# A change to a kernel

A Trainium2 kernel in Tile. Each change is traced through the code before it is run; then its result is given, and at the end why.

## The inputs

From the reference program:

~~~python
D_MODEL = 1024
BATCH = 1
SEQ = 1024
DEPTH = 1
MEM_LEN = 256
SSM_WIDTH = D_MODEL // 2
SSM_GROUP = 16
SSM_GROUPS = SSM_WIDTH // SSM_GROUP
SSM_STATE = 64
SSM_LOG_STEP_MIN = math.log(1e-3)
SSM_LOG_STEP_MAX = math.log(1e-1)
GLA_WIDTH = D_MODEL - SSM_WIDTH
GLA_HEADS = 4
GLA_DV = GLA_WIDTH // GLA_HEADS
GLA_DK = GLA_DV // 2
GLA_KEY_WIDTH = GLA_HEADS * GLA_DK
GLA_GATE_RANK = 16
GLA_TAU = 16.0
GLA_CHUNK = 16
MIX_WIDTH = SSM_WIDTH + GLA_WIDTH
IN_COLS = SSM_WIDTH + 2 * GLA_KEY_WIDTH + 2 * GLA_WIDTH + GLA_GATE_RANK
MEM_HEADS = 4
MEM_HEAD_DIM = D_MODEL // MEM_HEADS
D_FF = 4 * D_MODEL
DN_ALPHA = (2.0 * DEPTH) ** 0.25
DN_BETA = (8.0 * DEPTH) ** -0.25
LN_EPS = 1e-5
kernel_name = "hybrid_s5_gla_memxattn_deepnorm"
~~~

The reference program's inputs, by name, type and shape:

~~~text
x: float32 [1, 1024, 1024]
mem: float32 [1, 256, 1024]
emb_ln_g: float32 [1024]
emb_ln_b: float32 [1024]
mem_ln_g: float32 [1024]
mem_ln_b: float32 [1024]
w_in: float32 [1, 1024, 2064]
ssm_lam_re: float32 [1, 32, 64]
ssm_lam_im: float32 [1, 32, 64]
ssm_log_step: float32 [1, 32]
ssm_b_re: float32 [1, 32, 64, 16]
ssm_b_im: float32 [1, 32, 64, 16]
ssm_c_re: float32 [1, 32, 16, 64]
ssm_c_im: float32 [1, 32, 16, 64]
ssm_d: float32 [1, 32, 16]
w_glu: float32 [1, 512, 512]
b_glu: float32 [1, 512]
w_gate_up: float32 [1, 16, 256]
b_gate: float32 [1, 256]
gla_norm_g: float32 [1, 512]
w_out: float32 [1, 1024, 1024]
ln1_g: float32 [1, 1024]
ln1_b: float32 [1, 1024]
w_mq: float32 [1, 1024, 1024]
w_mkv: float32 [1, 1024, 2048]
w_mo: float32 [1, 1024, 1024]
ln2_g: float32 [1, 1024]
ln2_b: float32 [1, 1024]
w_ff1: float32 [1, 1024, 4096]
w_ff2: float32 [1, 4096, 1024]
ln3_g: float32 [1, 1024]
ln3_b: float32 [1, 1024]
~~~

## The kernel

This version passes the check below. Parts that the changes do not touch are left out, as marked.

~~~python
from contextlib import ExitStack
import concourse.bass as bass
import concourse.tile as tile
from concourse import mybir
from concourse._compat import with_exitstack
F32 = mybir.dt.float32
F32R = mybir.dt.float32r
I32 = mybir.dt.int32
U8 = mybir.dt.uint8
AF = mybir.ActivationFunctionType
ALU = mybir.AluOpType
AX = mybir.AxisListType
PSUM = bass.MemoryType.PSUM
DRAM = bass.MemoryType.DRAM
P = 128
D = 1024
SEQ = 1024
NT = SEQ // P
MEM = 256
NG = 32
NJ = NG // 2
SH = 16
T = 8
EPS = 1e-5
ALPHA = 2.0 ** 0.25
TAU = 16.0
LEVELS = (1, 2, 4, 8, 16, 32, 64)
MAGIC = 12582912.0
# ... lines 29 to 37 left out
):
    nc = tc.nc
    V = nc.vector
    A = nc.scalar
    G = nc.gpsimd
    PE = nc.tensor
    x, mem, out = x[0], mem[0], out[0]
    w_in, w_glu, w_gate_up, w_out = w_in[0], w_glu[0], w_gate_up[0], w_out[0]
    w_mq, w_mkv, w_mo, w_ff1, w_ff2 = w_mq[0], w_mkv[0], w_mo[0], w_ff1[0], w_ff2[0]
    dram = ctx.enter_context(tc.tile_pool(name="dram", bufs=1, space=DRAM))
    h0_d = dram.tile([SEQ, D], F32, name="h0_d")
    v_d = dram.tile([SEQ, 512], F32, name="v_d")
    sr_d = dram.tile([SEQ, 512], F32, name="sr_d")
    a_d = dram.tile([D, D], F32, name="a_d")
    vw_d = dram.tile([D, D], F32, name="vw_d")
    glr_d = dram.tile([32, SEQ], F32, name="glr_d")
    taps_d = dram.tile([NJ // 2, SH, 2, 2, 2 * P], F32, name="taps_d")
    const = ctx.enter_context(tc.tile_pool(name="const", bufs=1))
    small = ctx.enter_context(tc.tile_pool(name="small", bufs=4))
    rowp = ctx.enter_context(tc.tile_pool(name="rowp", bufs=1))
    rawp = ctx.enter_context(tc.tile_pool(name="rawp", bufs=4))
    wp = ctx.enter_context(tc.tile_pool(name="wp", bufs=5))
    arena = ctx.enter_context(tc.tile_pool(name="arena", bufs=9))
    stage = ctx.enter_context(tc.tile_pool(name="stage", bufs=2))
    psp = ctx.enter_context(tc.tile_pool(name="psp", bufs=2, space=PSUM))
    def slot(name, shape, dtype=F32):
        return arena.tile(shape, dtype, tag="s", name=name)
    def bank(tag="d", shape=(P, 512)):
        return psp.tile(list(shape), F32, tag=tag, bufs={"d": 3, "s": 3, "g": 2}[tag], name="ps_" + tag)
    def ts(e, o, i, s1, s2=None, op0=ALU.mult, op1=None):
        if s2 is None:
            e.tensor_scalar(out=o, in0=i, scalar1=s1, scalar2=None, op0=op0)
        else:
            e.tensor_scalar(out=o, in0=i, scalar1=s1, scalar2=s2, op0=op0, op1=op1)
    def tt(e, o, a, b, op):
        e.tensor_tensor(out=o, in0=a, in1=b, op=op)
    def stt(e, o, a, s, b, op0, op1):
        e.scalar_tensor_tensor(out=o, in0=a, scalar=s, in1=b, op0=op0, op1=op1)
    def act(o, i, f=AF.Copy, **kw):
        A.activation(out=o, in_=i, func=f, **kw)
    def split(hi, lo, src, scale=None, e=nc.vector):
        if scale is None:
            act(hi, src)
            tt(e, lo, src, hi.bitcast(F32), ALU.subtract)
        else:
            act(hi, src, scale=scale)
            stt(V, lo, src, scale, hi.bitcast(F32), ALU.mult, ALU.subtract)
    P3 = ((0, 0), (0, 1), (1, 0))
    def mm3(o, lhs, rhs, first, last):
        for n, (i, j) in enumerate(P3):
            PE.matmul(o, lhs(i), rhs(j), start=first and n == 0, stop=last and n == 2)
    def rsqrt(e, y, v, t):
        ts(e, y.bitcast(I32), v.bitcast(I32), -0.5, 1597463007.0, ALU.mult, ALU.add)
        for _ in range(3):
            stt(e, t, y, -0.5, y, ALU.mult, ALU.mult)
            tt(e, t, t, v, ALU.mult)
            stt(e, y, t, 1.5, y, ALU.add, ALU.mult)
    def rsqrt1(y, v, eps, t):
        vh, w = t[:, 0:1], t[:, 1:2]
        ts(V, vh, v, eps, -0.5, ALU.add, ALU.mult)
        ts(V, y.bitcast(I32), vh.bitcast(I32), -0.5, 1597463007.0 - 2.0 ** 30 - 2.0 ** 22, ALU.mult, ALU.add)
        for _ in range(3):
            stt(V, w, y, vh, y, ALU.mult, ALU.mult)
            stt(V, y, w, 1.5, y, ALU.add, ALU.mult)
    ident = const.tile([P, P], F32, name="ident")
    G.memset(ident, 0.0)
    G.affine_select(out=ident, in_=ident, compare_op=ALU.not_equal, fill=1.0, base=0,
                    pattern=[[-1, P]], channel_multiplier=1)
    def weight(src, shape, e=nc.vector):
        raw = rawp.tile(shape, F32, tag="raw", name="raw")
        nc.sync.dma_start(out=raw, in_=src)
        hl = wp.tile([P, 2] + list(shape[1:]), F32R, tag="w", name="hl")
        split(hl[:, 0], hl[:, 1], raw, e=e)
        return hl
    def wcols(src, k0, c0):
        return weight(src[k0 * P:(k0 + 2) * P, c0:c0 + 512].rearrange("(k p) n -> p k n", p=P), [P, 2, 512])
    def ln_rows(g, b):
        r = rowp.tile([P, 2, D], F32, tag="row", name="row")
        for i, v in enumerate((g, b)):
            if len(v.shape) == 1:
                v = v.rearrange("(o n) -> o n", o=1)
            nc.sync.dma_start(out=r[:, i, :], in_=v.to_broadcast([P, D]))
        return r
    def layer_norm(xt, rows):
        st = small.tile([P, 2, 6], F32, tag="st", name="st")
        mv = small.tile([P, 2], F32, tag="mv", name="mv")
        tq = small.tile([P, 3], F32, tag="tq", name="tq")
        for i in range(2):
            V.bn_stats(out=st[:, i, :], in_=xt[:, i * 512:(i + 1) * 512])
        V.bn_aggr(out=mv, in_=st)
        rsqrt1(tq[:, 0:1], mv[:, 1:2], EPS, tq[:, 1:3])
        stt(V, xt, xt, mv[:, 0:1], rows[:, 0, :], ALU.subtract, ALU.mult)
        lo_, hi_ = slice(0, 512), slice(512, D)
        stt(V, xt[:, lo_], xt[:, lo_], tq[:, 0:1], rows[:, 1, lo_], ALU.mult, ALU.add)
        act(xt[:, hi_], xt[:, hi_], scale=tq[:, 0:1])
        tt(G, xt[:, hi_], xt[:, hi_], rows[:, 1, hi_], ALU.add)
    def transposes(src_ap, dst):
        for b in range(2):
            pt = bank("s", (P, 4, P))
            for j in range(4):
                PE.transpose(pt[:, j, :], src_ap(4 * b + j), ident)
            hi, lo = dst(b)
            split(hi, lo, pt)
# ... lines 141 to 152 left out
    def h0(k, hl):
        return h0T[k // 4][hl][:, k % 4, :]
    def mem_proj(c0):
        ws = [weight(w_mkv[kk * 512:(kk + 1) * 512, c0:c0 + 256].rearrange("(k p) n -> p k n", p=P), [P, 4, 256], G)
              for kk in range(2)]
        ps = bank("d", (P, 2, MEM))
        for dk in range(2):
            for k in range(8):
                mm3(ps[:, dk, :], lambda i: ws[k // 4][:, i, k % 4, dk * P:(dk + 1) * P],
                    lambda j: mnT[:, j, k, :], k == 0, k == 7)
        o = stage.tile([P, 2, 2, MEM], F32R, tag="kv", bufs=1, name="kvT")
        split(o[:, 0], o[:, 1], ps)
        return o
    def mem_head(h, tag="d"):
        kT = mem_proj(h * 256)
        for ch in range(2):
            raw = rawp.tile([P, 4, 256], F32, tag="raw", name="wq")
            nc.sync.dma_start(out=raw, in_=w_mq[ch * 512:(ch + 1) * 512, h * 256:(h + 1) * 256]
                              .rearrange("(k p) n -> p k n", p=P))
            wq = wp.tile([P, 2, 2, 512], F32R, tag="w", name="wqT")
            for dk in range(2):
                ps = bank(tag, (P, 4, P))
                for ck in range(4):
                    PE.transpose(ps[:, ck, :], raw[:, ck, dk * P:(dk + 1) * P], ident)
                split(wq[:, 0, dk, :], wq[:, 1, dk, :], ps.rearrange("p a c -> p (a c)"))
            for c2 in range(2):
                ps = bank("d", (P, 2, MEM))
                for c in range(2):
                    ck = c2 * 2 + c
                    for dk in range(2):
                        mm3(ps[:, c, :], lambda i: wq[:, i, dk, ck * P:(ck + 1) * P],
                            lambda j: kT[:, j, dk, :], dk == 0, dk == 1)
                st = stage.tile([P, 2, MEM], F32, tag="rt", bufs=2, name="ast")
                act(st, ps)
                r0 = ch * 512 + c2 * 256
                nc.sync.dma_start(out=a_d[r0:r0 + 256, h * 256:(h + 1) * 256].rearrange("(c p) m -> p c m", p=P),
                                  in_=st)
        vT = mem_proj(D + h * 256)
        for n in range(2):
            wo = weight(w_mo[h * 256:(h + 1) * 256, n * 512:(n + 1) * 512].rearrange("(k p) n -> p k n", p=P),
                        [P, 2, 512], G)
            for mt in range(2):
                ps = bank()
                for dk in range(2):
                    mm3(ps, lambda i: vT[:, i, dk, mt * P:(mt + 1) * P], lambda j: wo[:, j, dk, :],
                        dk == 0, dk == 1)
                st = stage.tile([P, 512], F32, tag="rt", bufs=2, name="vst")
                act(st, ps)
                r0 = h * 256 + mt * P
                nc.sync.dma_start(out=vw_d[r0:r0 + P, n * 512:(n + 1) * 512], in_=st)
    mem_head(0, "g")
    def z_block(w, tok, t, epi):
        po = bank()
        for k in range(8):
            mm3(po, lambda i: tok(h0(k, i), t), lambda j: w[k // 2][:, j, k % 2, :], k == 0, k == 7)
        epi(t, po)
    def z_tm(w, tok, epi):
        for t in range(NT):
            z_block(w, tok, t, epi)
    def tok_block(ap, t):
        return ap[:, t * P:(t + 1) * P]
    def tok_stride(ap, t):
        return ap.rearrange("p (c t) -> p t c", t=T)[:, t, :]
    rows = ln_rows(emb_ln_g, emb_ln_b)
    wr = [wcols(w_in, 2 * kp, 1536) for kp in range(4)]
    xs = [slot("xs0", [P, 4, D])]
    h0T = [[slot(f"h0T{kh}{hl}", [P, 4, SEQ], F32R) for hl in range(2)] for kh in range(2)]
    U = slot("U", [P, NG, T, SH])
    ng = U.rearrange("p g t h -> p (g t h)")[:, 0:512]
    nc.sync.dma_start(out=ng, in_=gla_norm_g.to_broadcast([P, 512]))
    ts(G, ng, ng, 0.5)
    xs.append(slot("xs1", [P, 4, D]))
    def r_epi(t, po):
        th_ = stage.tile([P, 512], F32, tag="rt", bufs=2, name="rt")
        act(th_, po, AF.Tanh, scale=0.5)
        stt(V, th_, th_, 1.0, po, ALU.add, ALU.mult)
        tt(G, th_, th_, ng, ALU.mult)
        nc.sync.dma_start(out=sr_d[t * P:(t + 1) * P, :], in_=th_)
    def embed(tk):
        xt = xs[tk // 4][:, tk % 4, :]
        nc.sync.dma_start(out=xt, in_=x[tk * P:(tk + 1) * P, :])
        layer_norm(xt, rows)
        nc.sync.dma_start(out=h0_d[tk * P:(tk + 1) * P, :], in_=xt)
        transposes(lambda k: xt[:, k * P:(k + 1) * P],
                   lambda b: tuple(h0T[b][hl][:, :, tk * P:(tk + 1) * P] for hl in range(2)))
    for tk in range(NT):
        embed(tk)
        if tk:
            z_block(wr, tok_block, tk - 1, r_epi)
    z_block(wr, tok_block, NT - 1, r_epi)
    wu = [wcols(w_in, 2 * kp, 0) for kp in range(4)]
    z_tm(wu, tok_stride, lambda t, po: act(U[:, :, t, :], po.rearrange("c (g h) -> c g h", h=SH)))
    qk = slot("qk", [P, 4, SEQ])
    G.memset(qk[:, 0, 0:1], 0.0)
    mask = const.tile([P, 9, 64], U8, name="mask")
    prm_s = slot("prm", [P, 4096])
    mk = prm_s[:, 1792:1792 + 5 * P].rearrange("p (a t) -> p a t", a=5)
    ii, jj, xf, gt, ge = (mk[:, i, :] for i in range(5))
    ii, jj = ii.bitcast(I32), jj.bitcast(I32)
    G.iota(ii, pattern=[[1, P]], base=0, channel_multiplier=0)
    G.iota(jj, pattern=[[0, P]], base=0, channel_multiplier=1)
    tt(V, gt, ii, jj, ALU.is_gt)
    tt(V, ii, ii, jj, ALU.bitwise_xor)
    tt(V, xf, ii, gt, ALU.mult)
    def right(ap, s, two):
        return ap.rearrange("p (n w s) -> p n w s", w=2, s=s)[:, :, two, :]
    for li, s in enumerate(LEVELS):
        ts(V, ge, xf, float(s), op0=ALU.is_ge)
        stt(V, mask[:, li, :].rearrange("p (n s) -> p n s", s=s), right(xf, s, 1), float(2 * s),
            right(ge, s, 1), ALU.is_lt, ALU.mult)
    for two in range(2):
        V.tensor_copy(mask[:, 7 + two, :].rearrange("p (n s) -> p n s", s=1), right(ident, 1, two))
    par = rowp.tile([P, 2176], F32, tag="row", name="par")
    par_n = [0]
    def keep(*dims):
        n = 1
        for d in dims:
            n *= d
        o = par_n[0]
        par_n[0] += n
        names = "abcd"[:len(dims)]
        return par[:, o:o + n].rearrange("p (" + " ".join(names) + ") -> p " + " ".join(names),
                                         **dict(zip(names, dims)))
    scr = prm_s[:, 0:1024].rearrange("p (a j) -> p a j", j=NJ)
    scr_n = [0]
    def pt(n=1):
        i = scr_n[0]
        scr_n[0] += n
        return scr[:, i, :] if n == 1 else scr[:, i:i + n, :]
    e = V
    pm = stage.tile([P, P], F32, tag="cn", name="pm")
    lst = const.tile([P, 2], F32, name="lst")
# ... lines 285 to 288 left out
    G.tensor_copy(out=pm[64:80, :].rearrange("j (g p) -> j g p", g=2),
                  in_=lst[64:80, :].unsqueeze(2).to_broadcast([16, 2, 64]))
# ... lines 291 to 294 left out
    lr, li, ls = prm[:, 0, :], prm[:, 2, :], prm[:, 4, :]
    C2 = keep(2, NJ, SH)
    cps = bank("g", (P, 4, P))
    for ri, c in enumerate((ssm_c_re, ssm_c_im)):
        for jh in range(2):
            cn = stage.tile([P, P], F32, tag="cn", name="cn")
# ... lines 301 to 312 left out
    def exp_parts(z):
        zc, n, r, em, sc, kk = etmp
        ex, ex1 = pt(), pt()
        ts(e, zc, z, 88.0, -90.0, ALU.min, ALU.max)
        ts(e, n, zc, LOG2E, MAGIC, ALU.mult, ALU.add)
        ts(e, n, n, MAGIC, op0=ALU.subtract)
# ... lines 319 to 328 left out
        return ex, ex1
    def cmul(e, o_re, o_im, a_re, a_im, b_re, b_im, t):
        tt(e, o_re, a_re, b_re, ALU.mult)
        tt(e, t, a_im, b_im, ALU.mult)
        tt(e, o_re, o_re, t, ALU.subtract)
        tt(e, o_im, a_re, b_im, ALU.mult)
        tt(e, t, a_im, b_re, ALU.mult)
        tt(e, o_im, o_im, t, ALU.add)
# ... lines 337 to 343 left out
    ts(e, kk, kk, MAGIC, op0=ALU.subtract)
# ... lines 345 to 356 left out
    stt(e, sn, sn, 1.0, hh, ALU.add, ALU.mult)
    ts(e, cs, x2, 1.0 / f[16])
    for i, sg in ((14, -1), (12, 1), (10, -1), (8, 1), (6, -1), (4, 1), (2, -1)):
        stt(e, cs, cs, sg / f[i], x2, ALU.add, ALU.mult)
    ts(e, cs, cs, 1.0, op0=ALU.add)
    stt(e, cm1, sn, -2.0, sn, ALU.mult, ALU.mult)
    stt(e, sn, sn, 2.0, cs, ALU.mult, ALU.mult)
    ts(e, cs, cm1, 1.0, op0=ALU.add)
    e = G
    pw = keep(2, 9, NJ)
    tw = pt(4)
    G.memset(pw[:, 0, 0, :], 1.0)
# ... lines 369 to 401 left out
    nre, den, fre, fim = (pt() for _ in range(4))
# ... lines 403 to 414 left out
    tt(e, hh, nre, li, ALU.mult)
    tt(e, fim, fim, hh, ALU.subtract)
    tt(e, fim, fim, den, ALU.mult)
    Bb = keep(2, NJ, SH)
    b2 = prm_s[:, 1024:1792].rearrange("p (r j h) -> p r j h", r=3, j=NJ)
    for ri, b in enumerate((ssm_b_re, ssm_b_im)):
        nc.sync.dma_start(out=b2[:, ri], in_=b[0].rearrange("(j g) p h -> (g p) j h", g=2))
    cmul(e, Bb[:, 0], Bb[:, 1], b2[:, 0], b2[:, 1], fre.unsqueeze(2).to_broadcast([P, NJ, SH]),
         fim.unsqueeze(2).to_broadcast([P, NJ, SH]), b2[:, 2])
    NB = 2
    Ub = U.rearrange("c g t h -> c (g t h)").rearrange("c (b t f) -> c b t f", b=NJ // NB, t=T)
    class Batch:
        def __init__(self, bt):
            sa = slot("s5", [P, 4096])
            def region(o, pat, **kw):
                n = 1
                for v in kw.values():
                    n *= v
                return sa[:, o:o + n].rearrange(pat, **kw)
# ... lines 434 to 447 left out
        uT, Mt, Wt, wtmp, Sz, rot, rs, Vt, tmp, tmp9, Bz = (getattr(s, n_) for n_ in
            ('uT', 'Mt', 'Wt', 'wtmp', 'Sz', 'rot', 'rs', 'Vt', 'tmp', 'tmp9', 'Bz'))
# ... lines 450 to 498 left out
        uT, Mt, Wt, wtmp, Sz, rot, rs, Vt, tmp, tmp9, Bz = (getattr(s, n_) for n_ in
            ('uT', 'Mt', 'Wt', 'wtmp', 'Sz', 'rot', 'rs', 'Vt', 'tmp', 'tmp9', 'Bz'))
# ... lines 501 to 542 left out
        act(gl1, gl1, AF.Tanh, scale=0.7978845608028654)
        uo = Ub[:, bt].rearrange("c t (g h) -> c g t h", h=SH)
        ts(V, gl1, gl1, 1.0, op0=ALU.add)
# ... lines 546 to 555 left out
        for th in range(2):
# ... lines 557 to 561 left out
    wg_raw = stage.tile([P, 8, 16], F32, tag="cn", name="wg_raw")
    nc.sync.dma_start(out=wg_raw, in_=w_in[:, 2048:2064].rearrange("(k p) n -> p k n", p=P))
    wg = wp.tile([P, 8, 32], F32R, tag="w", name="wg")
    split(wg[:, :, 0:16], wg[:, :, 16:32], wg_raw)
    for th in range(2):
        po = bank()
# ... lines 568 to 571 left out
        gst = stage.tile([32, 512], F32, tag="rt", bufs=2, name="gst")
# ... lines 573 to 575 left out
    def v_epi(t, po):
        vs = stage.tile([P, 512], F32, tag="rt", bufs=2, name="vs")
        act(vs, po)
        nc.sync.dma_start(out=v_d[t * P:(t + 1) * P, :], in_=vs)
    z_tm(wv, tok_block, v_epi)
    g1 = slot("g1", [P, 4096])
    g2 = slot("g2", [P, 4096])
    g3 = slot("g3", [P, 4096])
    Y = [None, slot("Y1", [P, 4, SEQ])]
    Pc = g1[:, 0:2048].rearrange("p (a t) -> p a t", a=2)
    glr, wup = g2[:, 0:SEQ], g2[:, SEQ:SEQ + 256]
    bgate = const.tile([P, 2], F32, name="bgate")
    nc.sync.dma_start(out=bgate, in_=b_gate.rearrange("o (t p) -> p (o t)", p=P))
    G.memset(g2[:, 0:SEQ + 256], 0.0)
    nc.sync.dma_start(out=glr[0:32, :], in_=glr_d)
    for r in range(2):
        nc.sync.dma_start(out=wup[16 * r:16 * r + 16, :], in_=w_gate_up)
    for a in range(2):
        for th in range(2):
            po = bank()
            PE.matmul(po, wup[:, a * P:(a + 1) * P], glr[:, th * 512:(th + 1) * 512], start=True, stop=True)
            t1 = g1[:, 2048 + a * 1024 + th * 512:][:, 0:512]
            act(t1, po, AF.Abs, bias=bgate[:, a:a + 1])
            act(t1, t1, AF.Exp, scale=-1.0)
            ts(V, Pc[:, a, th * 512:(th + 1) * 512], po, bgate[:, a:a + 1], 0.0, ALU.add, ALU.min)
    for a in range(2):
        t1 = g1[:, 2048 + a * 1024:][:, 0:1024]
        act(t1, t1, AF.Ln, bias=1.0)
        tt(V, Pc[:, a, :], Pc[:, a, :], t1, ALU.subtract)
    y1f = Y[1].rearrange("p k t -> p (k t)")
    rw = rowp.tile([P, 2048], F32, tag="row", name="rw")
    def half(ap, *dims):
        return ap.rearrange("p (a t) -> p a t", a=2)
    EX = [[half(z) for z in (g1[:, 2048:3072], g3[:, 0:1024])], [half(y1f[:, z:z + 1024]) for z in (0, 1024)]]
    XR = [[z.rearrange("p (a h t) -> p a h t", a=2, h=2) for z in zs]
          for zs in ((g2[:, 0:1024], g2[:, 1024:2048]), (y1f[:, 2048:3072], y1f[:, 3072:4096]))]
    Rc = [half(z) for z in (g1[:, 3072:4096], rw[:, 0:1024])]
    Am = [z.rearrange("p (c h t) -> p c h t", c=4, h=4) for z in (g2[:, 2048:4096], g3[:, 2048:4096])]
    Sz = g3[:, 1024:1536].rearrange("p (a h v) -> p a h v", a=2, h=2)
    ktm_ = [g3[:, z:z + 256] for z in (1536, 1792)]
    on_ = [rw[:, z:z + 512] for z in (1024, 1536)]
    G.memset(g2[:, 0:2048], 0.0)
    G.memset(y1f[:, 2048:4096], 0.0)
    for hb in range(2):
        G.memset(Rc[hb], 0.0)
        G.memset(Am[hb], 0.0)
    G.memset(Sz, 0.0)
    nx = [0, 0]
    def pick(ap, s, two):
        return ap.rearrange("p a (n w s) -> p a n w s", w=2, s=s)[:, :, :, two, :]
    def parts(hb):
        t0 = hb * 512
        return qk[:, 0:2, t0:t0 + 512], qk[:, 2:4, t0:t0 + 512], Pc[:, :, t0:t0 + 512], Rc[hb]
    def scores(hb, stat, xr, mi, s, two):
        for cp in range(2):
            ps = bank("g", (P, 2, 4, 64))
            for c in range(2):
                cc = 2 * cp + c
                for a in range(2):
                    PE.matmul(ps[:, c, 2 * a:2 * a + 2, :], stat[:, a, cc * P:(cc + 1) * P],
                              xr[:, a, :, cc * 64:(cc + 1) * 64], start=True, stop=True)
            o = Am[hb][:, 2 * cp:2 * cp + 2].rearrange("p c h (n w s) -> p (c h) n w s", w=2, s=s)[:, :, :, two, :]
            m = mask[:, mi, :].rearrange("p (n s) -> p n s", s=s).unsqueeze(1).to_broadcast([P, 8, 64 // s, s])
            V.copy_predicated(o, m, ps.rearrange("p c h (n s) -> p (c h) n s", s=s))
    def diagonal(hb, two):
        q, k, pc, rc = parts(hb)
        xr = XR[hb][nx[hb] % 2]
        nx[hb] += 1
        for h in range(2):
            pr_ = slice(64 * h, 64 * h + 64)
            act(xr[pr_, :, h, :], pick(q[pr_], 1, two)[:, :, :, 0])
        scores(hb, k, xr, 7 + two, 1, two)
    def level(hb, li, s):
        q, k, pc, rc = parts(hb)
        xr, ex = XR[hb][nx[hb] % 2], EX[hb][nx[hb] % 2]
        nx[hb] += 1
        act(pick(ex, s, 1), pick(pc, s, 1), AF.Exp, scale=1.0 / TAU)
        for h in range(2):
            pr_ = slice(64 * h, 64 * h + 64)
            tt(V, xr[pr_, :, h, :].rearrange("p a (n s) -> p a n s", s=s), pick(q[pr_], s, 1),
               pick(ex[pr_], s, 1), ALU.mult)
        if s > 1:
            act(pick(ex, s, 0), pick(rc, s, 0), AF.Exp, scale=1.0 / TAU)
            tt(G, pick(ex, s, 0), pick(ex, s, 0), pick(k, s, 0), ALU.mult)
        scores(hb, ex if s > 1 else k, xr, li, s, 1)
        last = [pick(pc, s, w)[:, :, :, s - 1:s].to_broadcast([P, 2, 256 // s, s]) for w in range(2)]
        tt(G, pick(rc, s, 0), pick(rc, s, 0), last[1], ALU.add)
        tt(G, pick(pc, s, 1), pick(pc, s, 1), last[0], ALU.add)
    dec = [small.tile([P, 2, 4], F32, tag="dec", name="dec") for hb in range(2)]
    def finish(hb):
        q, k, pc, rc = parts(hb)
        act(pc, pc, AF.Exp, scale=1.0 / TAU)
        V.tensor_copy(dec[hb], pc.rearrange("p a (c t) -> p a c t", c=4)[:, :, :, P - 1])
        tt(V, pc, pc, q, ALU.mult)
        act(rc, rc, AF.Exp, scale=1.0 / TAU)
        tt(G, rc, rc, k, ALU.mult)
    for two in range(2):
        for hb in range(2):
            diagonal(hb, two)
    for li, s in enumerate(LEVELS):
        for hb in range(2):
            level(hb, li, s)
    for hb in range(2):
        finish(hb)
    glu = slot("glu", [P, 4096])
    glu_s = glu[:, 0:2048].bitcast(F32R).rearrange("p (b i k c) -> p b i k c", b=2, i=2, k=4)
    v_ = [glu[:, z:z + 512] for z in (2048, 2560)]
    sr_ = [glu[:, z:z + 512] for z in (3072, 3584)]
    Y[0] = slot("Y0", [P, 4, SEQ])
    wgl = [wcols(w_glu, 2 * kp, 0) for kp in range(2)]
    bglu = const.tile([P, 512], F32, name="bglu")
    nc.sync.dma_start(out=bglu, in_=b_glu.to_broadcast([P, 512]))
    def glu_in(t):
        gps = bank("s", (P, 4, P))
        for k in range(8):
            if k % 2 == 0:
                PE.transpose(gps[0:64, k // 2, :], Ub[:, k, t, :], ident)
            else:
                PE.matmul(gps[64:128, k // 2, :], Ub[:, k, t, :], ident, start=True, stop=True)
        gT = glu_s[:, t % 2]
        split(gT[:, 0], gT[:, 1], gps)
        po = bank()
        for k in range(4):
            mm3(po, lambda i: gT[:, i, k, :], lambda j: wgl[k // 2][:, j, k % 2, :], k == 0, k == 3)
        sg = stage.tile([P, 512], F32, tag="rt", bufs=2, name="sg")
        stt(V, sg, po, 0.5, bglu, ALU.mult, ALU.add)
        act(sg, sg, AF.Tanh, scale=0.5)
        sg8 = sg.rearrange("c (b f) -> c b f", b=8)
        stt(V, sg8, sg8, 1.0, Ub[:, :, t, :], ALU.add, ALU.mult)
        return sg
    def glu_out(t, sg):
        yp = bank("s", (P, 4, P))
        for k in range(4):
            PE.transpose(yp[:, k, :], sg[:, k * P:(k + 1) * P], ident)
        act(Y[0].rearrange("p k (c t) -> p k c t", t=T)[:, :, :, t], yp, scale=0.25)
    pend = []
    for t in range(T):
        pend.append((t, glu_in(t)))
        if len(pend) > 1:
            glu_out(*pend.pop(0))
    for z in pend:
        glu_out(*z)
    def gla_chunk(tk):
        hb, c = tk // 4, tk % 4
        q, k, qs, ks = parts(hb)
        cs_ = slice(c * P, (c + 1) * P)
        ktm, on, sr, vt = ktm_[tk % 2], on_[tk % 2], sr_[tk % 2], v_[tk % 2]
        nc.sync.dma_start(out=vt, in_=v_d[tk * P:(tk + 1) * P, :])
        nc.sync.dma_start(out=sr, in_=sr_d[tk * P:(tk + 1) * P, :])
        if tk < NT - 1:
            kp_ = bank("s", (P, 2, P))
            for a in range(2):
                PE.transpose(kp_[:, a, :], ks[:, a, cs_], ident)
            act(ktm.rearrange("p (a d) -> p a d", a=2), kp_)
        po = bank("s", (P, 4, P))
        for a in range(2):
            if tk:
                PE.matmul(po[:, 2 * a:2 * a + 2, :], qs[:, a, cs_], Sz[:, a], start=True, stop=False)
            for h in (2 * a, 2 * a + 1):
                PE.matmul(po[:, h, :], Am[hb][:, c, h, :], vt[:, h * P:(h + 1) * P],
                          start=tk == 0, stop=tk == 0 or h % 2 == 1)
        if tk < NT - 1:
            up = bank("s", (P, 2, 2, P))
            for a in range(2):
                PE.matmul(up[:, a], ktm[:, a * P:(a + 1) * P], vt[:, a * 256:(a + 1) * 256], start=True, stop=True)
            for a in range(2):
                for h in range(2):
                    pr_ = slice(64 * h, 64 * h + 64)
                    stt(V, Sz[pr_, a, h, :], Sz[pr_, a, h, :], dec[hb][pr_, a, c:c + 1], up[pr_, a, h, :],
                        ALU.mult, ALU.add)
        sq = small.tile([P, 12], F32, tag="sq", name="sq")
        for h in range(4):
            act(on[:, h * P:(h + 1) * P], po[:, h, :], AF.Square, accum_out=sq[:, h:h + 1])
        ts(V, sq[:, 0:4], sq[:, 0:4], 1.0 / P, EPS, ALU.mult, ALU.add)
        rsqrt(V, sq[:, 4:8], sq[:, 0:4], sq[:, 8:12])
        on4 = on.rearrange("p (h v) -> p h v", h=4)
        tt(V, on4, po, sq[:, 4:8].unsqueeze(2).to_broadcast([P, 4, P]), ALU.mult)
        tt(G, on, on, sr, ALU.mult)
        return tk, on
    def gla_out(tk, on):
        yp = bank("s", (P, 4, P))
        for h in range(4):
            PE.transpose(yp[:, h, :], on[:, h * P:(h + 1) * P], ident)
        act(Y[1][:, :, tk * P:(tk + 1) * P], yp)
    pend = []
    for tk in range(NT):
        pend.append(gla_chunk(tk))
        if len(pend) > 1:
            gla_out(*pend.pop(0))
    for z in pend:
        gla_out(*z)
    for h in range(1, 4):
        mem_head(h)
    def new_act(name):
        return [[slot(f"{name}{kh}{th}", [P, 2, 4, 512], F32R) for th in range(2)] for kh in range(2)]
    class Act:
        def __init__(self, name):
            self.t, self.name = {}, name
        def __call__(self, kh, th):
            if (kh, th) not in self.t:
                self.t[kh, th] = slot(f"{self.name}{kh}{th}", [P, 2, 4, 512], F32R)
            return self.t[kh, th]
        def lhs(self, k, i, t):
            return self(k // 4, t // 4)[:, i, k % 4, (t % 4) * P:(t % 4 + 1) * P]
        def rhs(self, k, j, th):
            return self(k // 4, th)[:, j, k % 4, :]
        def dst(self, t):
            return lambda b: tuple(self(b, t // 4)[:, hl, :, (t % 4) * P:(t % 4 + 1) * P] for hl in range(2))
    def dense(a, wsrc, epi):
        late = None
        for n in range(2):
            w = [wcols(wsrc, 2 * kp, n * 512) for kp in range(4)]
            for t in range(NT):
                po = bank()
                for k in range(8):
                    mm3(po, lambda i: a.lhs(k, i, t), lambda j: w[k // 2][:, j, k % 2, :], k == 0, k == 7)
                if late:
                    late()
                late = epi(n, t, po)
        if late:
            late()
    ya = Act("y")
    for kh in range(2):
        for th in range(2):
            for c in range(2):
                o = ya(kh, th)
                split(o[:, 0, 2 * c:2 * c + 2, :], o[:, 1, 2 * c:2 * c + 2, :],
                      Y[kh][:, 2 * c:2 * c + 2, th * 512:(th + 1) * 512])
    R = [slot(f"R{th}", [P, 4, D]) for th in range(2)]
    def res(t):
        return R[t // 4][:, t % 4, :]
    for t in range(NT):
        nc.sync.dma_start(out=res(t), in_=h0_d[t * P:(t + 1) * P, :])
    def post_norm(nxt, rows):
        def epi(n, t, po):
            r = res(t)[:, n * 512:(n + 1) * 512]
            stt(V, r, r, ALPHA, po, ALU.mult, ALU.add)
            if n == 1:
                layer_norm(res(t), rows)
                return lambda: transposes(lambda k: res(t)[:, k * P:(k + 1) * P], nxt.dst(t))
        return epi
    h1 = Act("h1")
    dense(ya, w_out, post_norm(h1, ln_rows(ln1_g, ln1_b)))
    pa = Act("p")
    def softmax_epi(n, t, po):
        sm = small.tile([P, 3, 2], F32, tag="sm", name="sm")
        V.reduce_max(out=sm[:, 0, :], in_=po.rearrange("p (h m) -> p h m", h=2), axis=AX.X)
        ts(V, sm[:, 0, :], sm[:, 0, :], -1.0 / 16.0)
        pr_ = stage.tile([P, 2, MEM], F32, tag="rt", bufs=2, name="prob")
        for h in range(2):
            act(pr_[:, h, :], po[:, h * MEM:(h + 1) * MEM], AF.Exp, scale=1.0 / 16.0, bias=sm[:, 0, h:h + 1],
                accum_out=sm[:, 1, h:h + 1])
        V.reciprocal(sm[:, 2, :], sm[:, 1, :])
        tt(V, pr_, pr_, sm[:, 2, :].unsqueeze(2).to_broadcast([P, 2, MEM]), ALU.mult)
        def late():
            pt_ = bank("s", (P, 4, P))
            for b in range(4):
                PE.transpose(pt_[:, b, :], pr_[:, b // 2, (b % 2) * P:(b % 2 + 1) * P], ident)
            hi, lo = pa.dst(t)(n)
            split(hi, lo, pt_)
        return late
    dense(h1, a_d, softmax_epi)
    h2 = Act("h2")
    dense(pa, vw_d, post_norm(h2, ln_rows(ln2_g, ln2_b)))
    rows3 = ln_rows(ln3_g, ln3_b)
    NGRP = 16
    def up(g):
        gT = slot("gT", [P, 2, 2, SEQ], F32R)
        w1 = [weight(w_ff1[:, fc * P:(fc + 1) * P].rearrange("(k p) n -> p k n", p=P), [P, 8, P])
              for fc in (2 * g, 2 * g + 1)]
        for th in range(2):
            for f_ in range(2):
                po = bank()
                for k in range(8):
                    mm3(po, lambda i: w1[f_][:, i, k, :], lambda j: h2.rhs(k, j, th), k == 0, k == 7)
                rl = stage.tile([P, 512], F32, tag="rt", bufs=2, name="rl")
                act(rl, po, AF.Relu)
                tt(G, rl, rl, rl, ALU.mult)
                split(gT[:, f_, 0, th * 512:(th + 1) * 512], gT[:, f_, 1, th * 512:(th + 1) * 512], rl)
        return gT
# ... lines 856 to 877 left out
_INS = ['x', 'mem', 'emb_ln_g', 'emb_ln_b', 'mem_ln_g', 'mem_ln_b', 'w_in', 'ssm_lam_re', 'ssm_lam_im',
# ... lines 879 to 881 left out
_OUTS = [((1, 1024, 1024), 'float32')]
def kernel(**inputs):
# ... lines 884 to 890 left out
    for name in _INS:
# ... lines 892 to 895 left out
        args.append(nc.dram_tensor(f"in_{name}_dram", a.shape, _mybir.dt.from_np(a.dtype), kind="ExternalInput").ap())
    for i, (shape, dtype) in enumerate(_OUTS):
        dt = _mybir.dt.from_np(_np.dtype(dtype))
        args.append(nc.dram_tensor(f"out_{i}_dram", shape, dt, kind="ExternalOutput").ap())
# ... lines 900 to 905 left out
~~~

## The check

Each version is built for the chip and then run in the instruction-level simulator with its race detector on. The run must end, and the outputs must be finite and agree with the reference within bounds. A version can fail by a data race, a semaphore race, a deadlock, NaN or inf, wrong values, a read of memory that it has not written, or a refusal by the build. The simulator fills memory that was never written with NaN and refuses most reads of bytes that still belong to an earlier tile. Tile gives a tile its slot at its first write; tiles of one tag take their slots in the order in which the code first writes them, while other ready work may be reordered; a deadlock over slots is found when the kernel is built.

## Change 1, to the kernel above

~~~diff
--- before.py
+++ after.py
@@ -163,7 +163,7 @@
         o = stage.tile([P, 2, 2, MEM], F32R, tag="kv", bufs=1, name="kvT")
         split(o[:, 0], o[:, 1], ps)
         return o
-    def mem_head(h, tag="d"):
+    def mem_k(h, tag="d"):
         kT = mem_proj(h * 256)
         for ch in range(2):
             raw = rawp.tile([P, 4, 256], F32, tag="raw", name="wq")
@@ -187,6 +187,7 @@
                 r0 = ch * 512 + c2 * 256
                 nc.sync.dma_start(out=a_d[r0:r0 + 256, h * 256:(h + 1) * 256].rearrange("(c p) m -> p c m", p=P),
                                   in_=st)
+    def mem_v(h):
         vT = mem_proj(D + h * 256)
         for n in range(2):
             wo = weight(w_mo[h * 256:(h + 1) * 256, n * 512:(n + 1) * 512].rearrange("(k p) n -> p k n", p=P),
@@ -200,7 +201,6 @@
                 act(st, ps)
                 r0 = h * 256 + mt * P
                 nc.sync.dma_start(out=vw_d[r0:r0 + P, n * 512:(n + 1) * 512], in_=st)
-    mem_head(0, "g")
     def z_block(w, tok, t, epi):
         po = bank()
         for k in range(8):
@@ -213,15 +213,23 @@
         return ap[:, t * P:(t + 1) * P]
     def tok_stride(ap, t):
         return ap.rearrange("p (c t) -> p t c", t=T)[:, t, :]
+    def load_x(th):
+        for i in range(4):
+            tk = th * 4 + i
+            nc.sync.dma_start(out=xs[th][:, i, :], in_=x[tk * P:(tk + 1) * P, :])
+    mem_k(0, "g")
+    xs = [slot("xs0", [P, 4, D])]
+    load_x(0)
     rows = ln_rows(emb_ln_g, emb_ln_b)
-    wr = [wcols(w_in, 2 * kp, 1536) for kp in range(4)]
-    xs = [slot("xs0", [P, 4, D])]
     h0T = [[slot(f"h0T{kh}{hl}", [P, 4, SEQ], F32R) for hl in range(2)] for kh in range(2)]
     U = slot("U", [P, NG, T, SH])
     ng = U.rearrange("p g t h -> p (g t h)")[:, 0:512]
     nc.sync.dma_start(out=ng, in_=gla_norm_g.to_broadcast([P, 512]))
     ts(G, ng, ng, 0.5)
     xs.append(slot("xs1", [P, 4, D]))
+    load_x(1)
+    mem_v(0)
+    wr = [wcols(w_in, 2 * kp, 1536) for kp in range(4)]
     def r_epi(t, po):
         th_ = stage.tile([P, 512], F32, tag="rt", bufs=2, name="rt")
         act(th_, po, AF.Tanh, scale=0.5)
@@ -230,7 +238,6 @@
         nc.sync.dma_start(out=sr_d[t * P:(t + 1) * P, :], in_=th_)
     def embed(tk):
         xt = xs[tk // 4][:, tk % 4, :]
-        nc.sync.dma_start(out=xt, in_=x[tk * P:(tk + 1) * P, :])
         layer_norm(xt, rows)
         nc.sync.dma_start(out=h0_d[tk * P:(tk + 1) * P, :], in_=xt)
         transposes(lambda k: xt[:, k * P:(k + 1) * P],
@@ -240,11 +247,7 @@
         if tk:
             z_block(wr, tok_block, tk - 1, r_epi)
     z_block(wr, tok_block, NT - 1, r_epi)
-    wu = [wcols(w_in, 2 * kp, 0) for kp in range(4)]
-    z_tm(wu, tok_stride, lambda t, po: act(U[:, :, t, :], po.rearrange("c (g h) -> c g h", h=SH)))
-    qk = slot("qk", [P, 4, SEQ])
-    G.memset(qk[:, 0, 0:1], 0.0)
-    mask = const.tile([P, 9, 64], U8, name="mask")
+    mask = const.tile([P, 7, 64], U8, name="mask")
     prm_s = slot("prm", [P, 4096])
     mk = prm_s[:, 1792:1792 + 5 * P].rearrange("p (a t) -> p a t", a=5)
     ii, jj, xf, gt, ge = (mk[:, i, :] for i in range(5))
@@ -256,12 +259,11 @@
     tt(V, xf, ii, gt, ALU.mult)
     def right(ap, s, two):
         return ap.rearrange("p (n w s) -> p n w s", w=2, s=s)[:, :, two, :]
-    for li, s in enumerate(LEVELS):
+    V.tensor_copy(mask[:, 0:2, :].rearrange("p a t -> p (a t)"), ident)
+    for li, s in enumerate(LEVELS[:5]):
         ts(V, ge, xf, float(s), op0=ALU.is_ge)
-        stt(V, mask[:, li, :].rearrange("p (n s) -> p n s", s=s), right(xf, s, 1), float(2 * s),
+        stt(V, mask[:, 2 + li, :].rearrange("p (n s) -> p n s", s=s), right(xf, s, 1), float(2 * s),
             right(ge, s, 1), ALU.is_lt, ALU.mult)
-    for two in range(2):
-        V.tensor_copy(mask[:, 7 + two, :].rearrange("p (n s) -> p n s", s=1), right(ident, 1, two))
     par = rowp.tile([P, 2176], F32, tag="row", name="par")
     par_n = [0]
     def keep(*dims):
@@ -362,7 +364,6 @@
     stt(e, cm1, sn, -2.0, sn, ALU.mult, ALU.mult)
     stt(e, sn, sn, 2.0, cs, ALU.mult, ALU.mult)
     ts(e, cs, cm1, 1.0, op0=ALU.add)
-    e = G
     pw = keep(2, 9, NJ)
     tw = pt(4)
     G.memset(pw[:, 0, 0, :], 1.0)
@@ -419,8 +420,12 @@
     b2 = prm_s[:, 1024:1792].rearrange("p (r j h) -> p r j h", r=3, j=NJ)
     for ri, b in enumerate((ssm_b_re, ssm_b_im)):
         nc.sync.dma_start(out=b2[:, ri], in_=b[0].rearrange("(j g) p h -> (g p) j h", g=2))
-    cmul(e, Bb[:, 0], Bb[:, 1], b2[:, 0], b2[:, 1], fre.unsqueeze(2).to_broadcast([P, NJ, SH]),
+    cmul(G, Bb[:, 0], Bb[:, 1], b2[:, 0], b2[:, 1], fre.unsqueeze(2).to_broadcast([P, NJ, SH]),
          fim.unsqueeze(2).to_broadcast([P, NJ, SH]), b2[:, 2])
+    wu = [wcols(w_in, 2 * kp, 0) for kp in range(4)]
+    z_tm(wu, tok_stride, lambda t, po: act(U[:, :, t, :], po.rearrange("c (g h) -> c g h", h=SH)))
+    qk = slot("qk", [P, 4, SEQ])
+    G.memset(qk[:, 0, 0:1], 0.0)
     NB = 2
     Ub = U.rearrange("c g t h -> c (g t h)").rearrange("c (b t f) -> c b t f", b=NJ // NB, t=T)
     class Batch:
@@ -581,8 +586,12 @@
     g1 = slot("g1", [P, 4096])
     g2 = slot("g2", [P, 4096])
     g3 = slot("g3", [P, 4096])
-    Y = [None, slot("Y1", [P, 4, SEQ])]
-    Pc = g1[:, 0:2048].rearrange("p (a t) -> p a t", a=2)
+    dc, o = {}, 0
+    for s in LEVELS + (P,):
+        w = 2 * SEQ // s
+        dc[s] = g1[:, o:o + w].rearrange("p (a t) -> p a t", a=2)
+        o += w
+    dc_all = g1[:, 0:o]
     glr, wup = g2[:, 0:SEQ], g2[:, SEQ:SEQ + 256]
     bgate = const.tile([P, 2], F32, name="bgate")
     nc.sync.dma_start(out=bgate, in_=b_gate.rearrange("o (t p) -> p (o t)", p=P))
@@ -594,94 +603,82 @@
         for th in range(2):
             po = bank()
             PE.matmul(po, wup[:, a * P:(a + 1) * P], glr[:, th * 512:(th + 1) * 512], start=True, stop=True)
-            t1 = g1[:, 2048 + a * 1024 + th * 512:][:, 0:512]
+            t1 = g3[:, a * 1024 + th * 512:][:, 0:512]
             act(t1, po, AF.Abs, bias=bgate[:, a:a + 1])
             act(t1, t1, AF.Exp, scale=-1.0)
-            ts(V, Pc[:, a, th * 512:(th + 1) * 512], po, bgate[:, a:a + 1], 0.0, ALU.add, ALU.min)
+            ts(V, dc[1][:, a, th * 512:(th + 1) * 512], po, bgate[:, a:a + 1], 0.0, ALU.add, ALU.min)
     for a in range(2):
-        t1 = g1[:, 2048 + a * 1024:][:, 0:1024]
+        t1 = g3[:, a * 1024:][:, 0:1024]
         act(t1, t1, AF.Ln, bias=1.0)
-        tt(V, Pc[:, a, :], Pc[:, a, :], t1, ALU.subtract)
-    y1f = Y[1].rearrange("p k t -> p (k t)")
+        tt(V, dc[1][:, a, :], dc[1][:, a, :], t1, ALU.subtract)
+    for s in LEVELS:
+        pair = dc[s].rearrange("p a (n w) -> p a n w", w=2)
+        tt(V, dc[2 * s], pair[:, :, :, 0], pair[:, :, :, 1], ALU.add)
+    act(dc_all, dc_all, AF.Exp, scale=1.0 / TAU)
     rw = rowp.tile([P, 2048], F32, tag="row", name="rw")
-    def half(ap, *dims):
-        return ap.rearrange("p (a t) -> p a t", a=2)
-    EX = [[half(z) for z in (g1[:, 2048:3072], g3[:, 0:1024])], [half(y1f[:, z:z + 1024]) for z in (0, 1024)]]
-    XR = [[z.rearrange("p (a h t) -> p a h t", a=2, h=2) for z in zs]
-          for zs in ((g2[:, 0:1024], g2[:, 1024:2048]), (y1f[:, 2048:3072], y1f[:, 3072:4096]))]
-    Rc = [half(z) for z in (g1[:, 3072:4096], rw[:, 0:1024])]
-    Am = [z.rearrange("p (c h t) -> p c h t", c=4, h=4) for z in (g2[:, 2048:4096], g3[:, 2048:4096])]
-    Sz = g3[:, 1024:1536].rearrange("p (a h v) -> p a h v", a=2, h=2)
-    ktm_ = [g3[:, z:z + 256] for z in (1536, 1792)]
-    on_ = [rw[:, z:z + 512] for z in (1024, 1536)]
-    G.memset(g2[:, 0:2048], 0.0)
-    G.memset(y1f[:, 2048:4096], 0.0)
+    Q = g2.rearrange("p (a h t) -> p a h t", a=2, h=2)
+    K = qk[:, 2:4, :]
+    Am = g3.rearrange("p (c h t) -> p c h t", c=8, h=4)
+    S = rw[:, 0:256].rearrange("p (a v) -> p a v", a=2)
+    ktm_ = [rw[:, z:z + 256] for z in (256, 512)]
+    on_ = [rw[:, z:z + 512] for z in (768, 1280)]
+    for h in range(2):
+        G.memset(Q[64 - 64 * h:128 - 64 * h, :, h, :], 0.0)
     for hb in range(2):
-        G.memset(Rc[hb], 0.0)
-        G.memset(Am[hb], 0.0)
-    G.memset(Sz, 0.0)
-    nx = [0, 0]
+        G.memset(Am[:, 4 * hb:4 * hb + 4], 0.0)
+    G.memset(S, 0.0)
+    hrow = [slice(0, 64), slice(64, 128)]
     def pick(ap, s, two):
         return ap.rearrange("p a (n w s) -> p a n w s", w=2, s=s)[:, :, :, two, :]
-    def parts(hb):
-        t0 = hb * 512
-        return qk[:, 0:2, t0:t0 + 512], qk[:, 2:4, t0:t0 + 512], Pc[:, :, t0:t0 + 512], Rc[hb]
-    def scores(hb, stat, xr, mi, s, two):
-        for cp in range(2):
+    def scores(c, s, po):
+        for a in range(2):
+            xr = Q[:, a, :, c * P:(c + 1) * P]
+            if s:
+                xr = xr.rearrange("p h (n w s) -> p h n w s", w=2, s=s)[:, :, :, 1, :]
+            PE.matmul(po[:, 2 * a:2 * a + 2], K[:, a, c * P:(c + 1) * P], xr, start=True, stop=True)
+    def diagonal(hb):
+        tb = slice(hb * 512, hb * 512 + 512)
+        for h in range(2):
+            act(Q[hrow[h], :, h, tb], qk[hrow[h], 0:2, tb])
+        for c in range(4 * hb, 4 * hb + 4):
+            po = bank("g", (P, 4, P))
+            scores(c, 0, po)
+            V.copy_predicated(Am[:, c], mask[:, 0:2].rearrange("p a t -> p (a t)").unsqueeze(1)
+                              .to_broadcast([P, 4, P]), po)
+        for h in range(2):
+            tt((V, G)[h], Q[hrow[h], :, h, tb], Q[hrow[h], :, h, tb], dc[1][hrow[h], :, tb], ALU.mult)
+    def level(hb, li, s):
+        for cp in range(2 * hb, 2 * hb + 2):
             ps = bank("g", (P, 2, 4, 64))
             for c in range(2):
-                cc = 2 * cp + c
-                for a in range(2):
-                    PE.matmul(ps[:, c, 2 * a:2 * a + 2, :], stat[:, a, cc * P:(cc + 1) * P],
-                              xr[:, a, :, cc * 64:(cc + 1) * 64], start=True, stop=True)
-            o = Am[hb][:, 2 * cp:2 * cp + 2].rearrange("p c h (n w s) -> p (c h) n w s", w=2, s=s)[:, :, :, two, :]
-            m = mask[:, mi, :].rearrange("p (n s) -> p n s", s=s).unsqueeze(1).to_broadcast([P, 8, 64 // s, s])
-            V.copy_predicated(o, m, ps.rearrange("p c h (n s) -> p (c h) n s", s=s))
-    def diagonal(hb, two):
-        q, k, pc, rc = parts(hb)
-        xr = XR[hb][nx[hb] % 2]
-        nx[hb] += 1
+                scores(2 * cp + c, s, ps[:, c])
+            o = Am[:, 2 * cp:2 * cp + 2].rearrange("p c h (n w s) -> p (c h) n w s", w=2, s=s)[:, :, :, 1, :]
+            i = ps.rearrange("p c h (n s) -> p (c h) n s", s=s)
+            if s < 32:
+                m = mask[:, 2 + li, :].rearrange("p (n s) -> p n s", s=s).unsqueeze(1).to_broadcast([P, 8, 64 // s, s])
+                V.copy_predicated(o, m, i)
+            else:
+                for n in range(64 // s):
+                    rows_ = slice(2 * s * n, 2 * s * n + s)
+                    act(o[rows_, :, n, :], i[rows_, :, n, :])
+        tb = slice(hb * 512, hb * 512 + 512)
+        nb = 256 // s
+        d = [pick(dc[s][:, :, hb * 2 * nb:(hb + 1) * 2 * nb], 1, w)[:, :, :, 0] for w in range(2)]
         for h in range(2):
-            pr_ = slice(64 * h, 64 * h + 64)
-            act(xr[pr_, :, h, :], pick(q[pr_], 1, two)[:, :, :, 0])
-        scores(hb, k, xr, 7 + two, 1, two)
-    def level(hb, li, s):
-        q, k, pc, rc = parts(hb)
-        xr, ex = XR[hb][nx[hb] % 2], EX[hb][nx[hb] % 2]
-        nx[hb] += 1
-        act(pick(ex, s, 1), pick(pc, s, 1), AF.Exp, scale=1.0 / TAU)
-        for h in range(2):
-            pr_ = slice(64 * h, 64 * h + 64)
-            tt(V, xr[pr_, :, h, :].rearrange("p a (n s) -> p a n s", s=s), pick(q[pr_], s, 1),
-               pick(ex[pr_], s, 1), ALU.mult)
-        if s > 1:
-            act(pick(ex, s, 0), pick(rc, s, 0), AF.Exp, scale=1.0 / TAU)
-            tt(G, pick(ex, s, 0), pick(ex, s, 0), pick(k, s, 0), ALU.mult)
-        scores(hb, ex if s > 1 else k, xr, li, s, 1)
-        last = [pick(pc, s, w)[:, :, :, s - 1:s].to_broadcast([P, 2, 256 // s, s]) for w in range(2)]
-        tt(G, pick(rc, s, 0), pick(rc, s, 0), last[1], ALU.add)
-        tt(G, pick(pc, s, 1), pick(pc, s, 1), last[0], ALU.add)
-    dec = [small.tile([P, 2, 4], F32, tag="dec", name="dec") for hb in range(2)]
-    def finish(hb):
-        q, k, pc, rc = parts(hb)
-        act(pc, pc, AF.Exp, scale=1.0 / TAU)
-        V.tensor_copy(dec[hb], pc.rearrange("p a (c t) -> p a c t", c=4)[:, :, :, P - 1])
-        tt(V, pc, pc, q, ALU.mult)
-        act(rc, rc, AF.Exp, scale=1.0 / TAU)
-        tt(G, rc, rc, k, ALU.mult)
-    for two in range(2):
-        for hb in range(2):
-            diagonal(hb, two)
+            q = pick(Q[hrow[h], :, h, tb], s, 1)
+            tt((V, G)[h], q, q, d[0][hrow[h]].unsqueeze(3).to_broadcast([64, 2, nb, s]), ALU.mult)
+        k = pick(K[:, :, tb], s, 0)
+        tt(G, k, k, d[1].unsqueeze(3).to_broadcast([P, 2, nb, s]), ALU.mult)
+    for hb in range(2):
+        diagonal(hb)
     for li, s in enumerate(LEVELS):
         for hb in range(2):
             level(hb, li, s)
-    for hb in range(2):
-        finish(hb)
     glu = slot("glu", [P, 4096])
     glu_s = glu[:, 0:2048].bitcast(F32R).rearrange("p (b i k c) -> p b i k c", b=2, i=2, k=4)
     v_ = [glu[:, z:z + 512] for z in (2048, 2560)]
     sr_ = [glu[:, z:z + 512] for z in (3072, 3584)]
-    Y[0] = slot("Y0", [P, 4, SEQ])
+    Y = [slot(f"Y{i}", [P, 4, SEQ]) for i in range(2)]
     wgl = [wcols(w_glu, 2 * kp, 0) for kp in range(2)]
     bglu = const.tile([P, 512], F32, name="bglu")
     nc.sync.dma_start(out=bglu, in_=b_glu.to_broadcast([P, 512]))
@@ -708,6 +705,7 @@
         for k in range(4):
             PE.transpose(yp[:, k, :], sg[:, k * P:(k + 1) * P], ident)
         act(Y[0].rearrange("p k (c t) -> p k c t", t=T)[:, :, :, t], yp, scale=0.25)
+    mem_k(1)
     pend = []
     for t in range(T):
         pend.append((t, glu_in(t)))
@@ -715,34 +713,30 @@
             glu_out(*pend.pop(0))
     for z in pend:
         glu_out(*z)
+    mem_v(1)
+    mem_k(2)
+    mem_v(2)
     def gla_chunk(tk):
-        hb, c = tk // 4, tk % 4
-        q, k, qs, ks = parts(hb)
-        cs_ = slice(c * P, (c + 1) * P)
         ktm, on, sr, vt = ktm_[tk % 2], on_[tk % 2], sr_[tk % 2], v_[tk % 2]
         nc.sync.dma_start(out=vt, in_=v_d[tk * P:(tk + 1) * P, :])
         nc.sync.dma_start(out=sr, in_=sr_d[tk * P:(tk + 1) * P, :])
         if tk < NT - 1:
             kp_ = bank("s", (P, 2, P))
             for a in range(2):
-                PE.transpose(kp_[:, a, :], ks[:, a, cs_], ident)
+                PE.transpose(kp_[:, a, :], K[:, a, tk * P:(tk + 1) * P], ident)
             act(ktm.rearrange("p (a d) -> p a d", a=2), kp_)
         po = bank("s", (P, 4, P))
-        for a in range(2):
+        for h in range(4):
             if tk:
-                PE.matmul(po[:, 2 * a:2 * a + 2, :], qs[:, a, cs_], Sz[:, a], start=True, stop=False)
-            for h in (2 * a, 2 * a + 1):
-                PE.matmul(po[:, h, :], Am[hb][:, c, h, :], vt[:, h * P:(h + 1) * P],
-                          start=tk == 0, stop=tk == 0 or h % 2 == 1)
+                PE.matmul(po[:, h, :], Q[:, h // 2, h % 2, tk * P:(tk + 1) * P], S[:, h // 2, :], start=True, stop=False)
+            PE.matmul(po[:, h, :], Am[:, tk, h, :], vt[:, h * P:(h + 1) * P], start=tk == 0, stop=True)
         if tk < NT - 1:
             up = bank("s", (P, 2, 2, P))
             for a in range(2):
                 PE.matmul(up[:, a], ktm[:, a * P:(a + 1) * P], vt[:, a * 256:(a + 1) * 256], start=True, stop=True)
-            for a in range(2):
-                for h in range(2):
-                    pr_ = slice(64 * h, 64 * h + 64)
-                    stt(V, Sz[pr_, a, h, :], Sz[pr_, a, h, :], dec[hb][pr_, a, c:c + 1], up[pr_, a, h, :],
-                        ALU.mult, ALU.add)
+            tt(G, S, S, dc[P][:, :, tk:tk + 1].to_broadcast([P, 2, P]), ALU.mult)
+            for h in range(2):
+                tt(V, S[hrow[h]], S[hrow[h]], up[hrow[h], :, h, :], ALU.add)
         sq = small.tile([P, 12], F32, tag="sq", name="sq")
         for h in range(4):
             act(on[:, h * P:(h + 1) * P], po[:, h, :], AF.Square, accum_out=sq[:, h:h + 1])
@@ -764,8 +758,8 @@
             gla_out(*pend.pop(0))
     for z in pend:
         gla_out(*z)
-    for h in range(1, 4):
-        mem_head(h)
+    mem_k(3)
+    mem_v(3)
     def new_act(name):
         return [[slot(f"{name}{kh}{th}", [P, 2, 4, 512], F32R) for th in range(2)] for kh in range(2)]
     class Act:
@@ -781,19 +775,19 @@
             return self(k // 4, th)[:, j, k % 4, :]
         def dst(self, t):
             return lambda b: tuple(self(b, t // 4)[:, hl, :, (t % 4) * P:(t % 4 + 1) * P] for hl in range(2))
-    def dense(a, wsrc, epi):
-        late = None
+    late = []
+    def flush(keep=0):
+        while len(late) > keep:
+            late.pop(0)()
+    def dense(a, wsrc, epi, lag):
         for n in range(2):
             w = [wcols(wsrc, 2 * kp, n * 512) for kp in range(4)]
             for t in range(NT):
                 po = bank()
                 for k in range(8):
                     mm3(po, lambda i: a.lhs(k, i, t), lambda j: w[k // 2][:, j, k % 2, :], k == 0, k == 7)
-                if late:
-                    late()
-                late = epi(n, t, po)
-        if late:
-            late()
+                flush(lag - 1)
+                epi(n, t, po)
     ya = Act("y")
     for kh in range(2):
         for th in range(2):
@@ -810,12 +804,14 @@
         def epi(n, t, po):
             r = res(t)[:, n * 512:(n + 1) * 512]
             stt(V, r, r, ALPHA, po, ALU.mult, ALU.add)
-            if n == 1:
+            if n == 0:
+                late.append(lambda: None)
+            else:
                 layer_norm(res(t), rows)
-                return lambda: transposes(lambda k: res(t)[:, k * P:(k + 1) * P], nxt.dst(t))
+                late.append(lambda: transposes(lambda k: res(t)[:, k * P:(k + 1) * P], nxt.dst(t)))
         return epi
     h1 = Act("h1")
-    dense(ya, w_out, post_norm(h1, ln_rows(ln1_g, ln1_b)))
+    dense(ya, w_out, post_norm(h1, ln_rows(ln1_g, ln1_b)), 2)
     pa = Act("p")
     def softmax_epi(n, t, po):
         sm = small.tile([P, 3, 2], F32, tag="sm", name="sm")
@@ -827,16 +823,16 @@
                 accum_out=sm[:, 1, h:h + 1])
         V.reciprocal(sm[:, 2, :], sm[:, 1, :])
         tt(V, pr_, pr_, sm[:, 2, :].unsqueeze(2).to_broadcast([P, 2, MEM]), ALU.mult)
-        def late():
+        def tail():
             pt_ = bank("s", (P, 4, P))
             for b in range(4):
                 PE.transpose(pt_[:, b, :], pr_[:, b // 2, (b % 2) * P:(b % 2 + 1) * P], ident)
             hi, lo = pa.dst(t)(n)
             split(hi, lo, pt_)
-        return late
-    dense(h1, a_d, softmax_epi)
+        late.append(tail)
+    dense(h1, a_d, softmax_epi, 2)
     h2 = Act("h2")
-    dense(pa, vw_d, post_norm(h2, ln_rows(ln2_g, ln2_b)))
+    dense(pa, vw_d, post_norm(h2, ln_rows(ln2_g, ln2_b)), 2)
     rows3 = ln_rows(ln3_g, ln3_b)
     NGRP = 16
     def up(g):
@@ -844,6 +840,8 @@
         w1 = [weight(w_ff1[:, fc * P:(fc + 1) * P].rearrange("(k p) n -> p k n", p=P), [P, 8, P])
               for fc in (2 * g, 2 * g + 1)]
         for th in range(2):
+            if th:
+                flush()
             for f_ in range(2):
                 po = bank()
                 for k in range(8):
~~~

### Trace

1. The diff in order.
   - `mem_head` splits into `mem_k` and `mem_v` (stage tags `kv` and `rt`, pool tags `w` and `raw`).
   - `mem_k(0,"g")`, `load_x` and `mem_v(0)` move around the `xs`, `h0T` and `U` slots; `wr` comes later.
   - The x load leaves `embed`.
   - `mask` becomes 7 rows.
   - Table arithmetic moves from G to V.
   - `wu`, its `z_tm` and `qk` move after the tables.
   - The gate prefix sums become a decay pyramid `dc` in g1; Q takes g2, Am takes g3, and S, ktm and on take `rw`.
   - `scores`, `diagonal` and `level` are rewritten, and `finish` goes.
   - The Y1 slot is named later, beside Y0.
   - `mem_k(1)` precedes the GLU; heads 1 and 2 precede GLA.
   - State update and output matmuls change.
   - `late` becomes a list with lag 2, flushed in `up`.

2. Start-up. `load_x(0)` writes `xs[0][:, i, :]` for tokens i; `load_x(1)` follows the append and uses tk 4..7. `embed(0)`, `embed(3)` and `embed(7)` read xs0 row 0, xs0 row 3 and xs1 row 3, each written under that name. `ng` sits in U until `r_epi(7)`. The U writes of `z_tm(wu)` come later in program order on the same tile, so the tracked write-after-read closes it.

3. Arena, 9 slots. Where mnT lives is not printed, so count it as one. Embedding: mnT, xs0, four h0T, U, xs1 make 8, and prm makes 9. `qk` is first written after all embedding readers of xs are emitted, so two slots are free by then. The `s5` stage then holds mnT, four h0T, U, qk and s5, and prm at most at its start: within 9. GLA holds mnT, U, qk, g1, g2, g3, glu, Y0, Y1: 9, with h0T, prm and s5 finished. This is the same set as before, although Y1 starts later.

4. Does `mem_k(1)` starve while `wgl` is held? Tag `w` has 5 slots: wgl takes 2, `ws` takes 2, and one wq makes 5. The second wq can use a slot of `ws`, whose last reader is already emitted. kT uses `kv`, bufs=1; `mem_v(1)` takes it after the a_d matmuls. `rt` has no pending `sg` at that call. No cycle forms.

5. Masks. `mask[:, 0:2]` flattens to 128 columns and receives ident. Levels 0..4 fill rows 2..6, the last legal row. Levels 5 and 6 never read `mask`, since `if s < 32` guards it. For s=32, `rows_` are 0:32 and 64:96; for s=64 they are 0:64. These are the left-half keys of right-half columns, exactly the xor range [s,2s). Rows outside keep what they held: scores of the diagonal or earlier levels, or the Am memset zeros.

6. Pyramid widths: 2048+1024+512+256+128+64+32+16 = 4080, inside 4096. For s=1 the pair sum gives [P,2,512], matching dc[2]; s=8 gives [P,2,64]; s=64 gives [P,2,8] in dc[128]. The Exp covers exactly the 4080 written elements. `t1` moved to g3 and is consumed before the Am memsets on the same tile.

7. Is all of Q written? For h=0 the memset covers partitions 64:128; for h=1 it covers 0:64. `act(Q[hrow[h], :, h, tb], ...)` fills the other halves for both hb. The earlier glr and wup bytes are read before the memset in tracked order. No NaN enters the zero-padded products.

8. Recurrence. The diagonal stores q·k, then multiplies Q by dc[1]. At s=1, t=2n+1 and j=2n give q_t·decay(t)·k_j, as required. Then right q gets the left block's decay and left k gets the right block's. After level s, q carries decay from the 2s-block start through t, and k carries decay from j+1 to its end. At s=8, nb=32: `pick` over 64 dc entries gives 32, matching 512/16. At s=64, nb=4. After the last level Q and K are relative to the 128-token chunk.

9. Operand shapes. The level rhs is [P,2,64/s,s] against output [P,2,64]. Is that mismatch refused? The retained `PE.matmul(up[:, a], ..., vt[:, a*256:(a+1)*256])` pairs [P,2,128] with [P,256], so equal counts suffice. Each output stays in one 2 KiB bank: 2×4×64×4 bytes = 2048. G touches only SBUF; PSUM goes to V or ACT. V operands for h=1 both begin at partition 64, so the Trainium skill's differing-quadrant hang for two SBUF inputs does not apply.

10. Accumulation flags. For tk=3, each h issues start=True from S, then start=False from Am into the same columns. The next h's start clears bits over the bank, but the previous head is finished, so nothing later should add to it. The Trainium skill's PSUM page describes that clearing as bits only, not data. tk=0 uses start=True alone. For `scores`, two start=True writes to disjoint columns never accumulate.

11. State. S is zeroed in rw[0:256]; ktm occupies 256:768 and on occupies 768:1792, disjoint. The G multiply by `dc[P][:, :, tk:tk+1]` precedes V adding `up[hrow[h], :, h, :]`, shape [64,2,128] on both sides. Q's zero half selects one head. The matmul reads S before the update by tracked dependency. tk=7 skips the update.

12. Lag 2. In softmax at t=5, `flush(1)` runs tail 3 and leaves 4; prob 5 takes the slot of 3. Two `rt` slots suffice. Across calls, h1 transposes 6 and 7 run at t=0 and t=1 of the next dense, before t=4 reads that half. Likewise pa tails 6 and 7 run before `pa.lhs` reaches t=4. For h2, `up` th=0 reads only tokens 0..511, and th=1 starts with `flush()`. Each closure binds its own t through the epi call.

13. Does the lag exceed the arena? R 2, old activation 4, new 3 make 9. The fourth new tile is first written by a t=4 tail, after t=3 last read the old first half. It fits. R is not modified before pending transposes: the next post_norm stt lies past them.

14. `e = V` in the tables touches full-partition SBUF arithmetic where printed; some of those lines, and `down` with `s5_tables`, are left out and cannot be checked. V executes after its inputs through Tile's tracking.

15. Weighing. No traced step gives a fault. The riskiest new access is `h2.rhs(k, j, 1)` with transposes pending, closed by `if th: flush()`. The remaining doubt is unseen use of renamed helpers. The forecast is a pass.

Verdict before the run: it passes the check (chance of passing: 83 in 100).

### Result

The version passed the check.

## Why change 1 passed

A near version read memory that it had not written, or went out of bounds:

~~~text
RuntimeError: Attempt to read data for sbuf tensor p11_5965 (id: 348) accessed memory that's potentially conflicting with
  - h100_4996 (line 64, id: 279)
~~~

From that version to this one:

~~~diff
--- before.py
+++ after.py
@@ -805,5 +805,7 @@
             r = res(t)[:, n * 512:(n + 1) * 512]
             stt(V, r, r, ALPHA, po, ALU.mult, ALU.add)
-            if n == 1:
+            if n == 0:
+                late.append(lambda: None)
+            else:
                 layer_norm(res(t), rows)
                 late.append(lambda: transposes(lambda k: res(t)[:, k * P:(k + 1) * P], nxt.dst(t)))
~~~

The place most likely to break is the hand-over of pending work from the softmax `dense` to `dense(pa, vw_d, ...)`. After softmax, `late` holds the tails of (n=1, t=6) and (n=1, t=7). Both write `p11`, since `pa.dst(t)(n)` gives `self(1, 1)`.

In the next call, trip n=0, t=0 runs `flush(lag - 1)`, that is `flush(1)`, which pops tail 6. `post_norm` then executes `late.append(lambda: None)`, so at t=1 the list again has two entries and `flush(1)` pops tail 7. The last 128-token columns of `p11` are therefore written long before `a.lhs(k, i, 7)` with k=4..7 reads them.

The near version appends nothing at n=0. One entry stays, `len(late) > keep` is false, and tail 7 waits until n=1, t=1. At n=0, t=7 the matmul reads columns of `p11` that no instruction has written.

`p11` is the tenth arena tile beside 2 `R`, 4 `h1` and 3 other `p` tiles. It needs a released slot, and the message shows it was that of `h100` (kh=0, th=0), whose bytes were still there. The message names the tiles, not the instruction; the t=7 read follows from the code. The deciding rule comes from the code: `flush(1)` never pops the last entry, so where it is the only drain, a carried last tail runs only after a later trip has appended behind it.

On a chip. No chip run of this version is shown, and a pass in the simulator leaves that open.

The trace in hindsight. Step 12 decided it, and its schedule is right: "Likewise pa tails 6 and 7 run before `pa.lhs` reaches t=4" (tail 6 at t=0, tail 7 at t=1). It gives no line for tail 7, however. The hand-over into softmax drains because `softmax_epi` appends every trip; into `post_norm` it drains in time only through `late.append(lambda: None)`, which no step mentions. Step 15 picked the `h2` flush as the riskiest access instead. Step 13's slot count is borne out by `p11` following `h100`.

Step 3 rests on an unprinted `mnT` allocation, and step 14 partly on left-out table lines; the pass settles both for the checker's build and simulation.

To carry over. When deferred writes move to a list shared across calls and drained to a fixed length, count the list trip by trip across each call boundary, including trips whose epilogue has no real work to append, up to the first read of the last deferred tile.
